# A change to a kernel

A Trainium2 kernel in raw Bass. Each change is traced through the code before it is run; then its result is given, and at the end why.

## The inputs

From the reference program:

~~~python
D_MODEL = 2048
BATCH = 1
SEQ = 256
DEPTH = 1
MIX_WIDTH = D_MODEL
HEAD_DIM = 128
DELTA_WIDTH = MIX_WIDTH // 2
N_DELTA_HEADS = DELTA_WIDTH // HEAD_DIM
DILATED_WIDTH = MIX_WIDTH - DELTA_WIDTH
N_DILATED_HEADS = DILATED_WIDTH // HEAD_DIM
DILATION_PAIRS = ((128, 1), (512, 4), (2048, 16))
N_BRANCH = 3
ATTN_BLOCK = 128
DELTA_CHUNK = 64
SHORT_CONV_WIDTH = 5
FFN_CONV_WIDTH = 3
D_FF = 5632
ROPE_THETA = 500000.0
ROT_DIM = HEAD_DIM // 4
NORM_EPS = 1e-6
NEG_INF = -1e30
PROJ_WIDTH = 4 * DELTA_WIDTH + 4 * N_DELTA_HEADS + 3 * N_BRANCH * DILATED_WIDTH
CTX_LEN = 256
GRID_W = 64
W_BRANCH = D_MODEL // 2
NA_HEADS = 16
NA_HEAD_DIM = W_BRANCH // NA_HEADS
NA_WIN_H = 8
NA_WIN_W = 16
POOL_WINDOWS = (2, 4, 8, 16)
POOL_GROUPS = len(POOL_WINDOWS)
POOL_GROUP_DIM = W_BRANCH // POOL_GROUPS
RWKV_HEAD_DIM = 64
RWKV_HEADS = W_BRANCH // RWKV_HEAD_DIM
RWKV_LORA = 64
RMS_EPS = 1e-6
LNX_EPS = 64e-5
NEG_INF_2 = -1e30
D_IN = int(sum(IN_SIZES))
def setup_inputs(seed=0):
    out = dict(first_inputs(seed))
    for name, value in second_inputs(seed + 1).items():
        if name != "x":
            out[name + "_2"] = value
    return out
def setup_inputs(seed=0):
    import zlib
    import numpy as np
    out = dict(_drawn_inputs(seed))
    spreads = {}
    factors = {'norm_mix_w': 3.861,
     'delta_norm_w': 6.03,
     'norm_ffn_w': 3.936,
     'norm_final_w': 2.72,
     'norm_g_2': 3.874,
     'b_mod_2': 3.989,
     'na_rpb_2': 200.0,
     'pool_scale_2': 17.894,
     'rw_w2_2': 8.0,
     'rw_k_k_2': 38.0,
     'rw_k_a_2': 4.713,
     'rw_lnx_g_2': 64.0,
     'rw_lnx_b_2': 200.0}
    for name, (base, spread) in spreads.items():
        noise = np.random.default_rng([zlib.crc32(name.encode()), seed]).standard_normal(out[name].shape)
        drawn = base * np.exp(spread * noise) if base else spread * noise
        out[name] = jnp.asarray(drawn.astype(out[name].dtype))
    for name, factor in factors.items():
        out[name] = (out[name] * factor).astype(out[name].dtype)
    return out
~~~

## The kernel

This version passes the check below. Parts that the changes do not touch are left out, as marked.

~~~python
import concourse.bass as bass
from concourse import mybir
import numpy as np
F32 = mybir.dt.float32
FR = mybir.dt.float32r
I32 = mybir.dt.int32
ACT = mybir.ActivationFunctionType
ALU = mybir.AluOpType
AX = mybir.AxisListType
P = 128
D = 2048
KT = D // P
T = 256
TT = T // P
HEADS = 8
DFF = 5632
FT = DFF // P
# ... lines 18 to 20 left out
NBR = 3
# ... lines 22 to 25 left out
WT = 8
class Chain:
    def __init__(self, eng, sem):
        self.eng, self.sem, self.n, self.it, self.per = eng, sem, 0, None, 0
    def enter(self, it, per):
        self.it, self.per, self.base = it, per, self.n
    def leave(self, trips):
        assert self.n - self.base == self.per, (self.sem, "per iteration", self.n - self.base)
        self.n = self.base + self.per * trips
        self.it = None
# ... lines 36 to 39 left out
def at(p, add=0, div=1, mul=1):
    k, it, per = p
    v = (k // div + add) * mul
    return v if it is None else it * (per // div * mul) + v
# ... lines 44 to 85 left out
        lo, hi = np.maximum(t - win // 2, 0), np.minimum(t + win // 2, T)
# ... lines 87 to 92 left out
    for b, (window, dil) in enumerate(((128, 1), (512, 4), (2048, 16))):
# ... lines 94 to 98 left out
def program(nc, a, out):
    base = -(-nc.sbuf_base // 64) * 64
    sems, mem = {}, {}
    def S(name):
        if name not in sems:
            sems[name] = nc.alloc_semaphore(name)
        return sems[name]
    def place(name, kb, shape, dtype=F32):
        mem[name] = nc.alloc_sbuf_tensor_at(name, shape, dtype, offset=base + int(kb * 1024))
        return mem[name]
    cc, ncc = const_columns()
    ring = place("ring", 0, [P, 2, KT * P])
    w_hi = place("w_hi", 16, [P, 2, KT * P], FR)
    w_lo = place("w_lo", 32, [P, 2, KT * P], FR)
# ... lines 113 to 139 left out
    mixed = place("mixed", W0 + 16, [P, KT, T])
# ... lines 141 to 156 left out
    sq = place("sq", I0, [P, KT, T])
# ... lines 158 to 166 stand in the diff
        n += per * trips
    total = n
    def act_split(act, p, w=KT * P):
# ... lines 170 to 173 left out
    def dve_split(dve, p, w=KT * P):
# ... lines 175 to 180 left out
    def tick(eng, split, p, w=KT * P):
        split(eng, ahead(p), w)
    def project(pe, p, rhs, out_ap, tiles=KT):
        s = p[0] % 2
        pe.wait_ge(S("panel_split"), at(p, 3))
        pe.wait_ge(S("proj_read"), at(p, 1))
        for k in range(tiles):
            hi, lo = w_hi[:, s, k * P:(k + 1) * P], w_lo[:, s, k * P:(k + 1) * P]
            xh, xl = rhs(k)
            nc.tensor.matmul(out_ap, hi, xh, start=k == 0, stop=False)
            nc.tensor.matmul(out_ap, hi, xl, start=False, stop=False)
            last = nc.tensor.matmul(out_ap, lo, xh, start=False, stop=k == tiles - 1)
        last.then_inc(S("panel_used"), 1)
    def project2(pe, p, rhs, bank):
# ... lines 195 to 197 left out
        for k in range(KT):
            hi, lo = w_hi[:, s, k * P:(k + 1) * P], w_lo[:, s, k * P:(k + 1) * P]
# ... lines 200 to 206 left out
    pbank = lambda p, n=T: banks[6 + p[0] % 2][:, 0:n]
    bars = {}
    def barrier(eng):
        bars[id(eng)] = bars.get(id(eng), 0) + 1
        eng.drain().then_inc(S("phase_done"), 1)
        eng.wait_ge(S("phase_done"), 4 * bars[id(eng)])
# ... lines 213 to 344 left out
                nc.gpsimd.tensor_tensor(M_[:, h], N_[:, h], bc(C("merge", l)), ALU.mult).then_inc(S("inv_pool"), 1)
    def sg_half(sg, h, add=1):
# ... lines 347 to 362 left out
        act.sem_inc(S("proj_read"), 1)
# ... lines 364 to 469 left out
    def delta_act(act, it):
        for k in range(16):
# ... lines 472 to 481 stand in the diff
                act.wait_ge(S("convolved"), at((k + 1, it, 12)))
                nc.scalar.activation(qkv[:, k, :], qkv[:, k, :], ACT.Silu).then_inc(S("silued"), 1)
# ... lines 484 to 527 left out
    def delta_dve(dve, ch, it):
        ch(nc.vector.memset(raw[:, :, 0:2], 0.0))
        ch(nc.vector.memset(raw[:, :, T + 2:T + 4], 0.0))
        for k in range(16):
            p = (first["delta"] + k, it, 16)
            if k < 12:
# ... lines 534 to 540 stand in the diff
                                                          ALU.mult, ALU.add)
# ... lines 542 to 632 left out
                nc.gpsimd.tensor_tensor(NT[:, d], NT[:, d], bc(C("before", d)), ALU.mult).then_inc(S("nt_ready"), 1)
# ... lines 634 to 671 left out
    def hd(it, u, per, k):
        return at((u * per + k, it, 2 * per))
    def dil_pe(pe, it):
# ... lines 675 to 687 stand in the diff
                    last = nc.tensor.transpose(b4(4 + m // 4)[:, m % 4, :], VC[u][:, b, t * P:(t + 1) * P], C("ident"))
# ... lines 689 to 695 stand in the diff
# ... lines 696 to 698 left out
        def turn_p(u):
            for q in range(TT):
                pe.wait_ge(S("p_ready"), hd(it, u, 2, q + 1))
                for m in range(2 * NBR):
# ... lines 703 to 710 stand in the diff
# ... lines 711 to 801 left out
    def whole_act(act, c, src, sem):
        act.wait_ge(S(sem), c)
        nc.scalar.copy(x_hi[:, :, :], src[:, :, :]).then_inc(S("whole_hi"), 1)
# ... lines 805 to 816 left out
    def add_dve(dve, name, it):
        for k in range(2):
            p = (first[name] + k, it, 2)
            dve.wait_ge(S("panel_used"), at(p, 3))
            xc = x[:, bass.ds(it * 2 + k, 1), :]
            nc.vector.tensor_tensor(xc, pbank(p).rearrange("p (a t) -> p a t", a=1), xc, ALU.add).then_inc(S("proj_read"), 1)
            tick(dve, dve_split, p)
    h_hi = place("h_hi", W0 + 16, [P, FT, T], FR)
# ... lines 825 to 842 stand in the diff
            nc.scalar.copy(h_hi[:, bass.ds(it * 2 + j, 1), :], fcv[:, j, 0:1, :]).then_inc(S("up_hi"), 1)
# ... lines 844 to 850 stand in the diff
                ch(nc.vector.tensor_scalar(fcv[:, j, g, :], fraw[:, j, g, 0:T], w(0), None, ALU.mult))
                ch(nc.vector.scalar_tensor_tensor(fcv[:, j, g, :], fraw[:, j, g, 1:1 + T], w(1), fcv[:, j, g, :],
# ... lines 853 to 858 stand in the diff
            dve.wait_ge(S("up_hi"), at((j + 1, it, 2)))
            nc.vector.tensor_tensor(h_lo[:, bass.ds(it * 2 + j, 1), :], fcv[:, j, 0:1, :],
                                    h_hi[:, bass.ds(it * 2 + j, 1), :].bitcast(F32), ALU.subtract).then_inc(S("h_ready"), 1)
    NC8, NP22 = 8, 22
    def down_pe(pe, it):
        for g in range(NC8 * FT):
# ... lines 865 to 872 left out
            hi, lo = (w[:, s, (g % KT) * P:(g % KT + 1) * P] for w in (w_hi, w_lo))
# ... lines 874 to 887 left out
    def down_dve(dve, it):
        c = 0
        for k in range(NP22):
            tick(dve, dve_split, (first["down"] + k, it, NP22))
            while c < NC8 and (c + 1) * FT <= (k + 1) * KT:
                dve.wait_ge(S("down_ready"), at((c + 1, it, NC8)))
                xc = x[:, bass.ds(it * NC8 + c, 1), :]
                nc.vector.tensor_tensor(xc, banks[6 + c % 2][:, 0:T].rearrange("p (a t) -> p a t", a=1), xc,
                                        ALU.add).then_inc(S("down_read"), 1)
                c += 1
    small2 = place("small2", 87.3125, [P, 480])
    s2 = lambda at_, n: small2[:, at_:at_ + n]
# ... lines 900 to 915 stand in the diff
    m_lo = place("m_lo", 124, [P, KT, T], FR)
    xc = place("xc", 140, [P, KT, T])
# ... lines 918 to 947 stand in the diff
# ... lines 948 to 984 left out
# ... lines 985 to 997 stand in the diff
                    nc.tensor.matmul(banks[2 * h + q][:, :], NAQ[u][r, q * P:(q + 1) * P], NAK[u][r, :],
                                     start=True, stop=True).then_inc(S("n_scored"), 1)
        def turn_p(u):
            for h in range(2):
                for q in range(TT):
                    pe.wait_ge(S("np_ready"), hd(it, u, 4, 2 * h + q + 1))
                    for m in range(4):
# ... lines 1005 to 1013 stand in the diff
# ... lines 1014 to 1033 left out
    def na_act(act, it):
# ... lines 1035 to 1041 left out
        def copy_p(u):
            for h in range(2):
                for q in range(TT):
                    act.wait_ge(S("np_turned"), hd(it, u, 4, 2 * h + q + 1))
                    nc.scalar.copy(NPT[:, h, :, q * P:(q + 1) * P], b4(2 * h + q)).then_inc(S("npt_ready"), 1)
        for u in range(2):
            for k in range(4):
# ... lines 1049 to 1055 stand in the diff
                tick(act, act_split, p)
# ... lines 1057 to 1064 left out
    def na_dve(dve, ch, it):
# ... lines 1066 to 1101 left out
        scaled(1)
# ... lines 1103 to 1109 stand in the diff
                v = NBI[u][:, h, :].rearrange("p (d c) -> p d c", d=6)
                last = nc.gpsimd.tensor_tensor(v, v, NCM[:, :].rearrange("p (a c) -> p a c", a=1).to_broadcast([P, 6, GRID]),
# ... lines 1112 to 1120 left out
    def pool_pe(pe, it):
        for k in range(4):
            p = (first["pool"] + k, it, 4)
# ... lines 1124 to 1130 stand in the diff
        last.then_inc(S("u_turned"), 1)
# ... lines 1132 to 1143 left out
    def pool_act(act, it):
        n = at((1, it, 1))
# ... lines 1146 to 1152 stand in the diff
                nc.scalar.activation(PG[:, k - 2, :], pbank(p), ACT.Silu).then_inc(S("proj_read"), 1)
            tick(act, act_split, p)
        act.wait_ge(S("u_turned"), n)
        nc.scalar.copy(PUT[:, :, :], banks[0][:, :].rearrange("p (t c) -> p t c", t=TT)).then_inc(S("utok_ready"), 1)
# ... lines 1157 to 1159 left out
    def pool_dve(dve, it):
# ... lines 1161 to 1163 left out
        dve.wait_ge(S("proj_read"), at((first["pool"] + 3, it, 4), 3))
        for c in range(2):
            last = nc.vector.scalar_tensor_tensor(B24[:, bass.ds(it * 2 + (WT + c), 1), :],
                                                  banks[3 + c][:, 0:T].rearrange("p (a t) -> p a t", a=1),
# ... lines 1168 to 1174 stand in the diff
    RA = place("RA", 196, [P, WT, T])
# ... lines 1176 to 1250 left out
    def rwkv_pe(pe, it):
# ... lines 1252 to 1256 left out
        for tau in range(4):
            sg = (RW + tau, it, 4)
# ... lines 1259 to 1265 stand in the diff
                    for r, b in ((slice(0, 64), 0), (slice(64, 128), 1)):
                        last = nc.tensor.matmul(b4(b)[:, 2 * d + j, :], WA[r, d, j, :], LW[r, tk:tk + P], start=True, stop=True)
            last.then_inc(S("wa_mm"), 1)
            pe.wait_ge(S("tilde_ready"), n4(1, 1))
# ... lines 1270 to 1400 left out
    def rwkv_dve(dve, ch, it):
# ... lines 1402 to 1488 left out
                nc.vector.tensor_tensor(hv(rNT, h), bk(h), mk("before"), ALU.mult).then_inc(S("nt_ready"), 1)
                nc.vector.tensor_tensor(hv(AakT, h), bk(4 + h), mk("before"), ALU.mult).then_inc(S("aak_ready"), 1)
# ... lines 1491 to 1528 left out
            dve.sem_inc(S("sg_free"), 1)
# ... lines 1530 to 1546 left out
        ch(nc.vector.tensor_tensor(Y_[:, :, :], Y_[:, :, :], KDs[:, :, :], ALU.add))
# ... lines 1548 to 1603 stand in the diff
            project(pe, p, lambda t: (m_hi[:, t, :], m_lo[:, t, :]), pbank(p))
    def last_act(act, it):
        for k in range(2):
            p = (first["wout2"] + k, it, 2)
            act.wait_ge(S("proj_read"), at(p, 3))
            tick(act, act_split, p)
    def last_dve(dve, it, k0=0, more=True):
        for k in range(2):
# ... lines 1612 to 1617 left out
            nc.vector.scalar_tensor_tensor(xt, pbank(p).rearrange("p (a t) -> p a t", a=1), gate, xt,
                                           ALU.mult, ALU.add).then_inc(S("proj_read"), 1)
            if more:
                tick(dve, dve_split, p)
# ... lines 1622 to 1628 stand in the diff
            s = p[0] % 2
            sp.wait_ge(S("panel_split"), at(p, 1))
            sp.dma_start(ring[:, s, 0:w], panel).then_inc(S(f"panel_loaded{s}"), 16)
        def one_of(w, i):
            return w[bass.ds(i, 1), :, :].rearrange("a p c -> (a p) c")
# ... lines 1634 to 1642 stand in the diff
            else:
                with sp.Fori(0, trips) as it:
# ... lines 1645 to 1647 left out
    def _(pe):
        pe.sem_inc(S("panel_used"), 2)
# ... lines 1650 to 1660 left out
        with pe.Fori(0, 8) as it:
            add_pe(pe, "wout", it)
        barrier(pe)
# ... lines 1664 to 1680 stand in the diff
# ... lines 1681 to 1697 left out
# ... lines 1698 to 1706 stand in the diff
        barrier(pe)
        norm2_pe(pe, 0, 6)
    @block.scalar
    def _(act):
        act.sem_inc(S("proj_read"), 2)
# ... lines 1712 to 1722 left out
# ... lines 1723 to 1746 stand in the diff
# ... lines 1747 to 1760 left out
        with act.Fori(0, 4) as it:
# ... lines 1762 to 1768 stand in the diff
# ... lines 1769 to 1771 left out
    def _(dve):
        ch = Chain(dve, S("dve_chain"))
        dve.sem_inc(S("panel_split"), 2)
# ... lines 1775 to 1799 left out
# ... lines 1800 to 1810 stand in the diff
        norm_dve(dve, ch, 3, x[:, :, :], x[:, :, :])
        dve.wait_ge(S("normed"), 3)
# ... lines 1813 to 1825 stand in the diff
# ... lines 1826 to 1842 left out
        with dve.Fori(0, 4) as it:
            ch.enter(it, CHAIN["rwkv"])
            rwkv_dve(dve, ch, it)
            ch.leave(4)
# ... lines 1847 to 1856 stand in the diff
        barrier(dve)
        norm2_dve(dve, ch, 6, x[:, :, :], 0, None, None)
        nc.vector.tensor_tensor(sq2[:, :, :], sq2[:, :, :], wide(GF2), ALU.mult).then_inc(S("result"), 1)
# ... lines 1860 to 1866 stand in the diff
        barrier(pool)
# ... lines 1868 to 1870 left out
# ... lines 1871 to 1880 stand in the diff
# ... lines 1881 to 1902 left out
# ... lines 1903 to 1909 stand in the diff
def per_channel(v):
    return np.ascontiguousarray(v.reshape(-1, P).T)
def host_arrays(i):
# ... lines 1913 to 1917 left out
    gates = np.zeros((D, P), np.float32)
# ... lines 1919 to 1949 left out
    o["w_pool"] = np.concatenate([u, g], 1).reshape(16, P, D)
# ... lines 1951 to 1958 stand in the diff
                         for r in range(2)], 0).reshape(P, 8, 2, 6 * GRID).transpose(1, 0, 2, 3)
# ... lines 1960 to 1964 left out
    tiled = lambda v: v.reshape(v.shape[0], -1, P).transpose(2, 1, 0).reshape(P, -1)
    o["small2"] = np.concatenate([
# ... lines 1967 to 1974 stand in the diff
# ... lines 1975 to 1984 left out
~~~

## The check

Each version is built for the chip and then run in the instruction-level simulator with its race detector on. The run must end, and the outputs must be finite and agree with the reference within bounds. A version can fail by a data race, a semaphore race, a deadlock, NaN or inf, wrong values, a read of memory that it has not written, or a refusal by the build. The simulator fills memory that was never written with NaN and refuses most reads of bytes that still belong to an earlier tile. The race detector takes semaphore waits and drains, with what follows from them, as order. Queue order serves between TensorE's matmuls and transposes, except in the row-tile case below; on another engine it does not order a compute instruction's write after an earlier compute instruction's read, whatever the distance. It also counts as data races, when nothing orders them, two engines on one PSUM bank and 32-partition quadrant, reads included; two matmuls from different row tiles of one tiling mode into one bank and quadrant; and two Pool instructions in which different Q7 cores both read or both write the same 16 partitions, the cores being counted from each operand's start partition. A wait on an engine's compute instruction covers its earlier compute instructions. Most reads of SBUF or PSUM bytes last written under another tensor's name are refused, padding included.

## Change 1, to the kernel above

~~~diff
--- before.py
+++ after.py
@@ -158,9 +158,9 @@
     dinv = (NT, N_, A_, AT, B2, B2T, A4, XT, M_)
     banks = [nc.alloc_psum_tensor(f"bank{i}", [P, 512], F32) for i in range(8)]
     b4 = lambda i: banks[i][:, :].rearrange("p (m c) -> p m c", m=4)
-    plan = [("gates", 1, 1), ("delta", 16, 2), ("dil", 18, 4), ("wout", 2, 8), ("up", 2, 44), ("down", 22, 2),
-            ("mod", 2, 24), ("na", 8, 4), ("pool", 4, 4), ("lora", 1, 1), ("kv", 2, 8), ("rg", 2, 8),
-            ("merge", 6, 16), ("wout2", 2, 8)]
+    plan = [("gates", 1, 1), ("delta", 16, 2), ("dil", 18, 4), ("wout", 2, 8), ("up", 6, 22), ("mod", 4, 1), ("down", 22, 2),
+            ("na", 8, 4), ("pool", 4, 4), ("lora", 1, 1), ("kv", 2, 8), ("rg", 2, 8),
+            ("merge", 18, 4), ("wout2", 2, 8)]
     first, n = {}, 0
     for name, per, trips in plan:
         first[name] = n
@@ -472,10 +472,10 @@
             p = (first["delta"] + k, it, 16)
             act.wait_ge(S("panel_used"), at(p, 3))
             if k < 12:
-                act.wait_ge(S("delta_done"), at((0, it, 1)))
+                act.wait_ge(S("delta_done"), 1 + at((0, it, 1)))
                 nc.scalar.copy(raw[:, k, 2:2 + T], pbank(p)).then_inc(S("proj_read"), 1)
             else:
-                act.wait_ge(S("delta_done"), at((0, it, 1)))
+                act.wait_ge(S("delta_done"), 1 + at((0, it, 1)))
                 nc.scalar.activation(zg[:, k - 12, :], pbank(p), ACT.Silu).then_inc(S("proj_read"), 1)
             tick(act, act_split, p)
             if k < 12:
@@ -534,7 +534,7 @@
                 dve.wait_ge(S("proj_read"), at(p, 3))
                 w = lambda j: cw_qkv[:, bass.ds(it * 60 + (k * 5 + j), 1)]
                 if k == 0:
-                    dve.wait_ge(S("delta_done"), at((0, it, 1)))
+                    dve.wait_ge(S("delta_done"), 1 + at((0, it, 1)))
                 ch(nc.vector.tensor_scalar(qkv[:, k, :], raw[:, k, 0:T], w(0), None, ALU.mult))
                 for j in range(1, 5):
                     last = nc.vector.scalar_tensor_tensor(qkv[:, k, :], raw[:, k, j:j + T], w(j), qkv[:, k, :],
@@ -675,13 +675,13 @@
         def turn(u, b):
             pe.wait_ge(S("proj_read"), at((first["dil"] + u * 9 + 3 * b + 1, it, 18), 3))
             pe.wait_ge(S("roped"), hd(it, u, 3, b))
-            pe.wait_ge(S("vtok_ready"), hd(it, u, 1, 0))
+            pe.wait_ge(S("vtok_ready"), 1 + hd(it, u, 1, 0))
             nc.tensor.matmul(banks[5][0:64, :], C("turn", 0, 64)[0:32, :], QK[u][0:32, 2 * b:2 * b + 2, :],
                              start=True, stop=True).then_inc(S("turned"), 1)
         def v_rows(u):
             pe.wait_ge(S("proj_read"), at((first["dil"] + u * 9 + 8, it, 18), 3))
             pe.wait_ge(S("roped"), hd(it, u, 3, 3))
-            pe.wait_ge(S("dil_out"), hd(it, u, 1, 0))
+            pe.wait_ge(S("dil_out"), 1 + hd(it, u, 1, 0))
             for b in range(NBR):
                 for t in range(TT):
                     m = 2 * b + t
@@ -689,7 +689,7 @@
             last.then_inc(S("v_turned"), 1)
         def scores(u):
             pe.wait_ge(S("roped"), hd(it, u, 3, 3))
-            pe.wait_ge(S("pt_ready"), hd(it, u, 2, 0))
+            pe.wait_ge(S("pt_ready"), 1 + hd(it, u, 2, 0))
             for q in range(TT):
                 for b in range(NBR):
                     last = nc.tensor.matmul(banks[2 * q + b // 2][:, (b % 2) * T:(b % 2 + 1) * T],
@@ -703,8 +703,8 @@
                     last = nc.tensor.transpose(b4(2 * q + m // 4)[:, m % 4, :], Sc[u][:, q, m * P:(m + 1) * P], C("ident"))
                 last.then_inc(S("p_turned"), 1)
         def mix(u):
-            pe.wait_ge(S("pt_ready"), hd(it, u, 2, 2))
-            pe.wait_ge(S("vtok_ready"), hd(it, u, 1, 1))
+            pe.wait_ge(S("pt_ready"), 1 + hd(it, u, 2, 2))
+            pe.wait_ge(S("vtok_ready"), 1 + hd(it, u, 1, 1))
             for m in range(2 * NBR):
                 last = nc.tensor.matmul(banks[4][:, 0:T], VT[u][:, m // 2, m % 2, :], PT[u][:, m, :],
                                         start=m == 0, stop=m == 2 * NBR - 1)
@@ -825,18 +825,42 @@
     h_lo = place("h_lo", W0 + 60, [P, FT, T], FR)
     fraw = place("fraw", W0 + 104, [P, 2, 2, T + 2])
     fcv = place("fcv", W0 + 108.25, [P, 2, 2, T])
+    cond_in = place("cond_in", 204.5, [P, 2 * KT])
+    CC = cond_in[:, :].rearrange("p (k c) -> p k c", c=2)
+    c_hi = place("c_hi", 204.75, [P, KT, 2], FR)
+    c_lo = place("c_lo", 205, [P, KT, 2], FR)
+    MOD = place("MOD", 206.5, [P, 3 * KT, 2])
+    UP = (0, 1, 3, 4)
+    def cond_act(act):
+        act.wait_ge(S("cond_loaded"), 16)
+        nc.scalar.activation(CC, CC, ACT.Silu).then_inc(S("cond"), 1)
+        act.wait_ge(S("cond"), 1)
+        nc.scalar.copy(c_hi[:, :, :], CC).then_inc(S("cond"), 1)
+    def cond_dve(dve):
+        dve.wait_ge(S("cond"), 2)
+        nc.vector.tensor_tensor(c_lo[:, :, :], CC, c_hi[:, :, :].bitcast(F32), ALU.subtract).then_inc(S("cond_split"), 1)
+    def mod_pe(pe, p):
+        project(pe, p, lambda t: (c_hi[:, t, :], c_lo[:, t, :]), pbank(p, 2))
+    def mod_act(act, p, row):
+        act.wait_ge(S("panel_used"), at(p, 3))
+        nc.scalar.copy(MOD[:, row, :], pbank(p, 2).rearrange("p (a c) -> p a c", a=1)).then_inc(S("proj_read"), 1)
+        tick(act, act_split, p)
     def up_pe(pe, it):
-        for k in range(4):
-            p = (first["up"] + k, it, 4)
-            project(pe, p, rhs_x, pbank(p))
+        for k in range(6):
+            p = (first["up"] + k, it, 6)
+            if k in UP:
+                project(pe, p, rhs_x, pbank(p))
+            else:
+                mod_pe(pe, p)
     def up_act(act, it):
         for j in range(2):
             for g in range(2):
-                p = (first["up"] + 2 * j + g, it, 4)
+                p = (first["up"] + UP[2 * j + g], it, 6)
                 act.wait_ge(S("panel_used"), at(p, 3))
-                act.wait_ge(S("h_ready"), at((j, it, 2)))
+                act.wait_ge(S("h_ready"), 1 + at((j, it, 2)))
                 nc.scalar.copy(fraw[:, j, g, 1:1 + T], pbank(p)).then_inc(S("proj_read"), 1)
                 tick(act, act_split, p)
+            mod_act(act, (first["up"] + UP[2 * j + 1] + 1, it, 6), bass.ds(it * 2 + j, 1))
             act.wait_ge(S("up_conv"), at((2 * j + 1, it, 4)))
             nc.scalar.activation(fcv[:, j, 0, :], fcv[:, j, 0, :], ACT.Silu).then_inc(S("up_silu"), 1)
             act.wait_ge(S("up_prod"), at((j + 1, it, 2)))
@@ -844,7 +868,7 @@
     def up_dve(dve, ch, it):
         for j in range(2):
             for g in range(2):
-                p = (first["up"] + 2 * j + g, it, 4)
+                p = (first["up"] + UP[2 * j + g], it, 6)
                 tick(dve, dve_split, p)
                 dve.wait_ge(S("proj_read"), at(p, 3))
                 w = lambda c: cw_ffn[:, bass.ds(it * 12 + (j * 6 + g * 3 + c), 1)]
@@ -853,6 +877,7 @@
                                                   ALU.mult, ALU.add))
                 nc.vector.scalar_tensor_tensor(fcv[:, j, g, :], fraw[:, j, g, 2:2 + T], w(2), fcv[:, j, g, :],
                                                ALU.mult, ALU.add).then_inc(S("up_conv"), 1)
+            tick(dve, dve_split, (first["up"] + UP[2 * j + 1] + 1, it, 6))
             dve.wait_ge(S("up_silu"), at((j + 1, it, 2)))
             dve.wait_ge(S("up_conv"), at((2 * j + 2, it, 4)))
             nc.vector.tensor_tensor(fcv[:, j, 0, :], fcv[:, j, 0, :], fcv[:, j, 1, :], ALU.mult).then_inc(S("up_prod"), 1)
@@ -900,16 +925,12 @@
     G2, BM, GF2, PSC = s2(0, 16), s2(16, 48), s2(64, 16), s2(80, 8)
     MU, W0P, A0P = s2(88, 24), s2(112, 16), s2(128, 16)
     KKP, KAP, RKP, LGP, LBP = (s2(144 + 8 * k, 8) for k in range(5))
-    CC = s2(184, 32).rearrange("p (k c) -> p k c", c=2)
-    MOD = s2(216, 96).rearrange("p (k c) -> p k c", c=2)
     GSC = s2(312, 32).rearrange("p (c k) -> p c k", c=2)
     MUI, MUH = s2(344, 24), s2(368, 24)
     KAI = s2(392, 8)
     NST = s2(400, 24)
     ELc = s2(424, 8).rearrange("p (d j c) -> p d j c", d=2, j=2)
     PAR = s2(440, 32)
-    c_hi = place("c_hi", 91, [P, KT, 2], FR)
-    c_lo = place("c_lo", 91.25, [P, KT, 2], FR)
     k_hi = place("k_hi", 108, [P, KT, T], FR)
     k_lo = place("k_lo", 124, [P, KT, T], FR)
     m_hi = place("m_hi", 108, [P, KT, T], FR)
@@ -918,30 +939,6 @@
     B24 = place("B24", 140, [P, 3 * WT, T])
     sq2 = place("sq2", 168, [P, KT, T])
     rstd2 = place("rstd2", 184, [P, T])
-    def cond_act(act):
-        act.wait_ge(S("block2_loaded"), 32)
-        nc.scalar.activation(CC, CC, ACT.Silu).then_inc(S("cond"), 1)
-        act.wait_ge(S("cond"), 1)
-        nc.scalar.copy(c_hi[:, :, :], CC).then_inc(S("cond"), 1)
-    def cond_dve(dve):
-        dve.wait_ge(S("cond"), 2)
-        nc.vector.tensor_tensor(c_lo[:, :, :], CC, c_hi[:, :, :].bitcast(F32), ALU.subtract).then_inc(S("cond_split"), 1)
-    def mod_pe(pe, it):
-        for k in range(2):
-            p = (first["mod"] + k, it, 2)
-            project(pe, p, lambda t: (c_hi[:, t, :], c_lo[:, t, :]), pbank(p, 2))
-    def mod_act(act, it):
-        for k in range(2):
-            p = (first["mod"] + k, it, 2)
-            act.wait_ge(S("proj_read"), at(p, 3))
-            tick(act, act_split, p)
-    def mod_dve(dve, it):
-        for k in range(2):
-            p = (first["mod"] + k, it, 2)
-            dve.wait_ge(S("panel_used"), at(p, 3))
-            nc.vector.tensor_scalar(MOD[:, bass.ds(it * 2 + k, 1), :], pbank(p, 2).rearrange("p (a c) -> p a c", a=1),
-                                    BM[:, bass.ds(it * 2 + k, 1)], None, ALU.add).then_inc(S("proj_read"), 1)
-            tick(dve, dve_split, p)
     def norm2_pe(pe, c, src_sem_count):
         pe.wait_ge(S("sq_ready"), src_sem_count)
         for k in range(KT):
@@ -985,13 +982,13 @@
     def na_pe(pe, it):
         def v_rows(u):
             pe.wait_ge(S("proj_read"), at((first["na"] + u * 4 + 2, it, 8), 3))
-            pe.wait_ge(S("nvt_ready"), hd(it, u, 1, 0))
+            pe.wait_ge(S("nvt_ready"), 1 + hd(it, u, 1, 0))
             for t in range(4):
                 last = nc.tensor.transpose(b4(4)[:, t, :], NAV[u][:, t * P:(t + 1) * P], C("ident"))
             last.then_inc(S("nv_turned"), 1)
         def scores(u):
             pe.wait_ge(S("proj_read"), at((first["na"] + u * 4 + 2, it, 8), 3))
-            pe.wait_ge(S("npt_ready"), hd(it, u, 4, 0))
+            pe.wait_ge(S("npt_ready"), 1 + hd(it, u, 4, 0))
             for h in range(2):
                 for q in range(TT):
                     r = slice(64 * h, 64 * h + 64)
@@ -1005,9 +1002,9 @@
                         last = nc.tensor.transpose(b4(2 * h + q)[:, m, :], NSc[:, h, q, m * P:(m + 1) * P], C("ident"))
                     last.then_inc(S("np_turned"), 1)
         def mix(u):
-            pe.wait_ge(S("npt_ready"), hd(it, u, 4, 4))
-            pe.wait_ge(S("nvt_ready"), hd(it, u, 1, 1))
-            pe.wait_ge(S("na_out"), hd(it, u, 1, 0))
+            pe.wait_ge(S("npt_ready"), 1 + hd(it, u, 4, 4))
+            pe.wait_ge(S("nvt_ready"), 1 + hd(it, u, 1, 1))
+            pe.wait_ge(S("na_out"), 1 + hd(it, u, 1, 0))
             for h in range(2):
                 for m in range(4):
                     last = nc.tensor.matmul(banks[5][64 * h:64 * h + 64, 0:T], NVT[u][:, m, 64 * h:64 * h + 64],
@@ -1049,7 +1046,7 @@
                 p = (first["na"] + u * 4 + k, it, 8)
                 act.wait_ge(S("panel_used"), at(p, 3))
                 if k == 3:
-                    act.wait_ge(S("na_out"), at((u, it, 2)))
+                    act.wait_ge(S("na_out"), 1 + at((u, it, 2)))
                     nc.scalar.activation(NAG[u][:, :], pbank(p), ACT.Silu).then_inc(S("proj_read"), 1)
                 else:
                     nc.scalar.copy((NAQ, NAK, NAV)[k][u][:, :], pbank(p, (T, 2 * T, 2 * T)[k])).then_inc(S("proj_read"), 1)
@@ -1103,7 +1100,7 @@
         put(1)
     def na_pool(pool, it):
         for u in range(2):
-            pool.wait_ge(S("na_out"), at((0, it, 2)))
+            pool.wait_ge(S("na_out"), 1 + at((0, it, 2)))
             pool.dma_start(NBI[u][:, :, :], a["rpb"][bass.ds(it * 2 + u, 1), :, :, :].rearrange("a p h c -> (a p) h c")).then_inc(S(f"bias_loaded{u}"), 16)
             pool.wait_ge(S(f"bias_loaded{u}"), at((1, it, 1), 0, 1, 16))
             for h in range(2):
@@ -1124,7 +1121,7 @@
             project(pe, p, rhs_x, pbank(p))
         n = at((1, it, 1))
         pe.wait_ge(S("proj_read"), at((first["pool"] + 1, it, 4), 3))
-        pe.wait_ge(S("pool_out"), at((0, it, 1)))
+        pe.wait_ge(S("pool_out"), 1 + at((0, it, 1)))
         for c in range(2):
             for t in range(TT):
                 last = nc.tensor.transpose(banks[0][:, t * T + c * P:t * T + (c + 1) * P], PU[:, c, t * P:(t + 1) * P], C("ident"))
@@ -1146,7 +1143,7 @@
         for k in range(4):
             p = (first["pool"] + k, it, 4)
             act.wait_ge(S("panel_used"), at(p, 3))
-            act.wait_ge(S("pool_out"), at((0, it, 1)))
+            act.wait_ge(S("pool_out"), 1 + at((0, it, 1)))
             if k < 2:
                 nc.scalar.copy(PU[:, k, :], pbank(p)).then_inc(S("proj_read"), 1)
             else:
@@ -1168,7 +1165,7 @@
                                                   PSC[:, bass.ds(it * 2 + c, 1)], PG[:, c:c + 1, :], ALU.mult, ALU.mult)
         last.then_inc(S("pool_out"), 1)
     def pool_pool(pool, it):
-        pool.wait_ge(S("pool_out"), at((0, it, 1)))
+        pool.wait_ge(S("pool_out"), 1 + at((0, it, 1)))
         nc.gpsimd.tensor_copy(PW[:, :, :].rearrange("p (a t) c -> p a t c", a=1), PWA[:, bass.ds(it, 1), :, :]).then_inc(S("pw_ready"), 1)
     KA = place("KA", 164, [P, WT, 2 * T])
     VA = place("VA", 180, [P, WT, 2 * T])
@@ -1259,7 +1256,7 @@
             n4 = lambda k, per: at((tau * per + k, it, 4 * per))
             pe.wait_ge(S("wa_ready"), at((1, it, 1), mul=16))
             pe.wait_ge(S("r_features"), n(1, 1))
-            pe.wait_ge(S("sg_free"), n4(0, 1))
+            pe.wait_ge(S("sg_free"), 1 + n4(0, 1))
             for d in range(2):
                 for j in range(2):
                     tk = r_tok(d, tau)
@@ -1548,56 +1545,73 @@
         g = B24[:, bass.ds(it * 2 + 2 * WT, 2), :]
         nc.vector.tensor_tensor(g, g, Y_[:, :, :], ALU.mult).then_inc(S("rwkv_done"), 1)
     def rwkv_pool(pool, it):
-        pool.wait_ge(S("rwkv_done"), at((0, it, 1)))
+        pool.wait_ge(S("rwkv_done"), 1 + at((0, it, 1)))
         pool.dma_start(WA[:, :, :, :], a["w2a2"][bass.ds(it, 1), :, :].rearrange("a p (d j c) -> (a p) d j c", d=2, j=2)).then_inc(S("wa_ready"), 16)
         for tau in range(4):
             inv_pool(pool, (RW + tau, it, 4), rinv)
     b_hi = place("b_hi", 164, [P, 3 * WT, T], FR)
     b_lo = place("b_lo", 140, [P, 3 * WT, T], FR)
-    GL = place("GL", 188, [P, 3, T])
-    MG = place("MG", 191, [P, 1, T])
-    MT_ = place("MT_", 192, [P, 1, T])
+    GL = place("GL", 188, [P, 2, 2, T])
+    MG = place("MG", 192, [P, 2, T])
+    MT_ = place("MT_", 194, [P, 2, T])
+    wbank = lambda p: banks[6 + p[0] % 2][:, :].rearrange("p (o t) -> p o t", o=2)
+    def branch_pe(pe, p, b):
+        s = p[0] % 2
+        pe.wait_ge(S("panel_split"), at(p, 3))
+        pe.wait_ge(S("proj_read"), at(p, 1))
+        for o in range(2):
+            for k in range(WT):
+                c = (o * WT + k) * P
+                hi, lo = w_hi[:, s, c:c + P], w_lo[:, s, c:c + P]
+                xh, xl = b_hi[:, b * WT + k, :], b_lo[:, b * WT + k, :]
+                nc.tensor.matmul(wbank(p)[:, o, :], hi, xh, start=k == 0, stop=False)
+                nc.tensor.matmul(wbank(p)[:, o, :], hi, xl, start=False, stop=False)
+                last = nc.tensor.matmul(wbank(p)[:, o, :], lo, xh, start=False, stop=k == WT - 1)
+        last.then_inc(S("panel_used"), 1)
     def merge_pe(pe, it):
-        for b in range(NBR):
-            p = (first["merge"] + 2 * b, it, 6)
-            project(pe, p, rhs_x, pbank(p))
-            p = (first["merge"] + 2 * b + 1, it, 6)
-            project(pe, p, lambda k: (b_hi[:, b * WT + k, :], b_lo[:, b * WT + k, :]), pbank(p), WT)
+        for k in range(18):
+            p = (first["merge"] + k, it, 18)
+            if k % 3 < 2:
+                project(pe, p, rhs_x, pbank(p))
+            else:
+                branch_pe(pe, p, k // 3 % NBR)
     def merge_act(act, it):
-        for k in range(6):
-            p = (first["merge"] + k, it, 6)
-            w = (KT if k % 2 == 0 or k == 5 else WT) * P
-            if k % 2 == 0:
+        for k in range(18):
+            p = (first["merge"] + k, it, 18)
+            step_ = k // 3
+            if k % 3 < 2:
                 act.wait_ge(S("panel_used"), at(p, 3))
-                act.wait_ge(S("merge_step"), at((k // 2, it, 3)))
-                nc.scalar.activation(GL[:, k // 2, :], pbank(p), ACT.Sigmoid).then_inc(S("proj_read"), 1)
+                if k % 3 == 0:
+                    act.wait_ge(S("merge_step"), 1 + at((step_, it, 6)))
+                nc.scalar.activation(GL[:, step_ % 2, k % 3, :], pbank(p), ACT.Sigmoid).then_inc(S("proj_read"), 1)
+                tick(act, act_split, p)
             else:
+                tick(act, act_split, p)
                 act.wait_ge(S("proj_read"), at(p, 3))
-            tick(act, act_split, p, w)
-        act.wait_ge(S("merge_step"), at((3, it, 3)))
-        nc.scalar.copy(m_hi[:, bass.ds(it, 1), :], MG[:, :, :]).then_inc(S("merge_hi"), 1)
+            if k % 9 == 8:
+                act.wait_ge(S("merge_step"), 2 + at((step_ + 1, it, 6)))
+                nc.scalar.copy(m_hi[:, bass.ds(it * 4 + k // 9 * 2, 2), :], MG[:, :, :]).then_inc(S("merge_hi"), 1)
     def merge_dve(dve, ch, it):
-        for k in range(6):
-            p = (first["merge"] + k, it, 6)
-            w = (KT if k % 2 == 0 or k == 5 else WT) * P
-            if k % 2 == 1:
+        for k in range(18):
+            p = (first["merge"] + k, it, 18)
+            if k % 3 == 2:
                 dve.wait_ge(S("panel_used"), at(p, 3))
                 dve.wait_ge(S("proj_read"), at(p, 2))
-                g = GL[:, k // 2:k // 2 + 1, :]
-                ps = pbank(p).rearrange("p (a t) -> p a t", a=1)
-                if k == 1:
-                    nc.vector.tensor_tensor(MG[:, :, :], ps, g, ALU.mult).then_inc(S("proj_read"), 1)
-                    dve.wait_ge(S("proj_read"), at(p, 3))
-                else:
-                    nc.vector.tensor_tensor(MT_[:, :, :], ps, g, ALU.mult).then_inc(S("proj_read"), 1)
-                    dve.wait_ge(S("proj_read"), at(p, 3))
+                g = GL[:, k // 3 % 2]
+                o = MG if k % 9 == 2 else MT_
+                nc.vector.tensor_tensor(o[:, :, :], wbank(p), g, ALU.mult).then_inc(S("proj_read"), 1)
+                dve.wait_ge(S("proj_read"), at(p, 3))
+                if k % 9 > 2:
                     ch(nc.vector.tensor_tensor(MG[:, :, :], MG[:, :, :], MT_[:, :, :], ALU.add))
                 dve.sem_inc(S("merge_step"), 1)
-            tick(dve, dve_split, p, w)
-        dve.wait_ge(S("merge_hi"), at((1, it, 1)))
-        nc.vector.tensor_tensor(m_lo[:, bass.ds(it, 1), :], MG[:, :, :], m_hi[:, bass.ds(it, 1), :].bitcast(F32),
-                                ALU.subtract).then_inc(S("merge_lo"), 1)
-        dve.wait_ge(S("merge_lo"), at((1, it, 1)))
+            tick(dve, dve_split, p)
+            if k % 9 == 8:
+                n = at((k // 9 + 1, it, 2))
+                ds = bass.ds(it * 4 + k // 9 * 2, 2)
+                dve.wait_ge(S("merge_hi"), n)
+                nc.vector.tensor_tensor(m_lo[:, ds, :], MG[:, :, :], m_hi[:, ds, :].bitcast(F32),
+                                        ALU.subtract).then_inc(S("merge_lo"), 1)
+                dve.wait_ge(S("merge_lo"), n)
     def last_pe(pe, it, k0=0):
         for k in range(2):
             p = (first["wout2"] + k0 + k, it, 2)
@@ -1622,7 +1636,7 @@
     block_cm = nc.Block()
     block = block_cm.__enter__()
     src = {"gates": "w_gates", "delta": "w_delta", "dil": "w_dil", "wout": "w_out", "up": "w_up", "down": "w_down",
-           "mod": "w_mod", "na": "w_na", "pool": "w_pool", "lora": "w_lora", "kv": "w_kv", "rg": "w_rg", "wout2": "w_out2"}
+           "na": "w_na", "pool": "w_pool", "lora": "w_lora", "kv": "w_kv", "rg": "w_rg", "wout2": "w_out2"}
     @block.sync
     def _(sp):
         def load(p, panel, w=KT * P):
@@ -1634,9 +1648,17 @@
         for name, per, trips in plan:
             if name == "merge":
                 with sp.Fori(0, trips) as it:
-                    for b in range(NBR):
-                        load((first[name] + 2 * b, it, per), one_of(a["w_logit"], it * NBR + b))
-                        load((first[name] + 2 * b + 1, it, per), one_of(a["w_branch"], it * NBR + b), WT * P)
+                    for k in range(per):
+                        w, i = (a["w_logit"], it * 12 + k // 3 * 2 + k % 3) if k % 3 < 2 else (a["w_branch"], it * 6 + k // 3)
+                        load((first[name] + k, it, per), one_of(w, i))
+            elif name == "up":
+                with sp.Fori(0, trips) as it:
+                    for k in range(per):
+                        w, i = (a["w_up"], it * 4 + UP.index(k)) if k in UP else (a["w_mod"], it * 2 + k // 3)
+                        load((first[name] + k, it, per), one_of(w, i))
+            elif name == "mod":
+                for k in range(per):
+                    load((first[name] + k, None, 0), a["w_mod"][3 * KT - per + k, :, :])
             elif trips == 1:
                 for k in range(per):
                     load((first[name] + k, None, 0), a[src[name]][k, :, :])
@@ -1664,17 +1686,16 @@
         norm_pe(pe, 2)
         pe.wait_ge(S("xsplit"), 2)
         barrier(pe)
+        pe.wait_ge(S("cond_split"), 1)
         with pe.Fori(0, 22) as it:
             up_pe(pe, it)
-        pe.wait_ge(S("h_ready"), FT)
+        for k in range(4):
+            mod_pe(pe, (first["mod"] + k, None, 0))
+        pe.wait_ge(S("h_ready"), 1 + FT)
         with pe.Fori(0, 2) as it:
             down_pe(pe, it)
         barrier(pe)
         norm_pe(pe, 3)
-        barrier(pe)
-        pe.wait_ge(S("cond_split"), 1)
-        with pe.Fori(0, 24) as it:
-            mod_pe(pe, it)
         barrier(pe)
         norm2_pe(pe, 0, 4)
         norm2_pe(pe, 1, 5)
@@ -1698,9 +1719,9 @@
         barrier(pe)
         pe.wait_ge(S("spilled"), 96)
         pe.wait_ge(S("whole_ready"), 2)
-        with pe.Fori(0, 16) as it:
+        with pe.Fori(0, 4) as it:
             merge_pe(pe, it)
-        pe.wait_ge(S("merge_lo"), KT)
+        pe.wait_ge(S("merge_lo"), KT // 2)
         with pe.Fori(0, 7) as it:
             last_pe(pe, it)
         last_pe(pe, None, 14)
@@ -1723,24 +1744,25 @@
         angles_act(act)
         with act.Fori(0, 4) as it:
             dil_act(act, it)
-        whole_act(act, HEADS, mixed, "dil_out")
+        whole_act(act, 1 + HEADS, mixed, "dil_out")
         with act.Fori(0, 8) as it:
             add_act(act, "wout", it)
         barrier(act)
         norm_act(act, 2, x[:, :, :])
         gain_act(act, 2, sq, g_ffn)
         barrier(act)
+        cond_act(act)
         with act.Fori(0, 22) as it:
             up_act(act, it)
+        for k in range(4):
+            mod_act(act, (first["mod"] + k, None, 0), slice(3 * KT - 4 + k, 3 * KT - 3 + k))
+        act.wait_ge(S("proj_read"), first["down"] + 2)
+        act.sem_inc(S("down_read"), 2)
         act.sem_inc(S("proj_read"), 2 * NP22)
         with act.Fori(0, 2) as it:
             down_act(act, it)
         barrier(act)
         norm_act(act, 3, x[:, :, :])
-        barrier(act)
-        cond_act(act)
-        with act.Fori(0, 24) as it:
-            mod_act(act, it)
         barrier(act)
         norm2_act(act, 4, x[:, :, :], 0, x_hi)
         norm2_act(act, 5, xc[:, :, :], 1, k_hi)
@@ -1762,7 +1784,7 @@
             rwkv_act(act, it)
         barrier(act)
         nc.scalar.copy(b_hi[:, :, :], B24[:, :, :]).then_inc(S("whole_hi"), 1)
-        with act.Fori(0, 16) as it:
+        with act.Fori(0, 4) as it:
             merge_act(act, it)
         with act.Fori(0, 7) as it:
             last_act(act, it)
@@ -1800,11 +1822,13 @@
         barrier(dve)
         ch(nc.vector.memset(fraw[:, :, :, 0:1], 0.0))
         ch(nc.vector.memset(fraw[:, :, :, T + 1:T + 2], 0.0))
+        cond_dve(dve)
         with dve.Fori(0, 22) as it:
             ch.enter(it, CHAIN["up"])
             up_dve(dve, ch, it)
             ch.leave(22)
-        dve.sem_inc(S("down_read"), 2)
+        for k in range(4):
+            tick(dve, dve_split, (first["mod"] + k, None, 0))
         with dve.Fori(0, 2) as it:
             down_dve(dve, it)
         barrier(dve)
@@ -1813,13 +1837,10 @@
         wide = lambda g: g.rearrange("p (k a) -> p k a", a=1).to_broadcast([P, KT, T])
         ch(nc.vector.tensor_tensor(x[:, :, :], x[:, :, :], wide(g_fin), ALU.mult))
         barrier(dve)
-        cond_dve(dve)
-        with dve.Fori(0, 24) as it:
-            mod_dve(dve, it)
-        dve.wait_ge(S("proj_read"), first["na"] + 2)
+        dve.wait_ge(S("block2_loaded"), 32)
+        ch(nc.vector.tensor_tensor(MOD[:, :, :], MOD[:, :, :], BM.rearrange("p (k a) -> p k a", a=1).to_broadcast([P, 3 * KT, 2]), ALU.add))
         for c in range(2):
             ch(nc.vector.scalar_tensor_tensor(GSC[:, c], MOD[:, KT:2 * KT, c], 1.0, G2, ALU.add, ALU.mult))
-        barrier(dve)
         norm2_dve(dve, ch, 4, x[:, :, :], 0, x_hi, x_lo)
         dve.wait_ge(S("block2_loaded"), 32)
         norm2_dve(dve, ch, 5, xc[:, :, :], 1, k_hi, k_lo)
@@ -1847,10 +1868,11 @@
         barrier(dve)
         dve.wait_ge(S("whole_hi"), 2)
         nc.vector.tensor_tensor(b_lo[:, :, :], B24[:, :, :], b_hi[:, :, :].bitcast(F32), ALU.subtract).then_inc(S("whole_ready"), 1)
-        with dve.Fori(0, 16) as it:
+        dve.sem_inc(S("merge_step"), 2)
+        with dve.Fori(0, 4) as it:
             ch.enter(it, CHAIN["merge"])
             merge_dve(dve, ch, it)
-            ch.leave(16)
+            ch.leave(4)
         with dve.Fori(0, 7) as it:
             last_dve(dve, it)
         last_dve(dve, None, 14, False)
@@ -1860,7 +1882,11 @@
     @block.gpsimd
     def _(pool):
         load_first(pool)
+        for name in ("delta_done", "h_ready", "na_out", "pool_out", "sg_free", "rwkv_done",
+                     "dil_out", "vtok_ready", "pt_ready", "nvt_ready", "npt_ready"):
+            pool.sem_inc(S(name), 1)
         pool.dma_start(x[:, :, :], a["x"]).then_inc(S("x_loaded"), 16)
+        pool.dma_start(cond_in[:, :], a["cond"]).then_inc(S("cond_loaded"), 16)
         barrier(pool)
         with pool.Fori(0, 2) as it:
             delta_pool(pool, it)
@@ -1871,10 +1897,9 @@
         barrier(pool)
         barrier(pool)
         barrier(pool)
-        pool.dma_start(small2[:, 0:216], a["small2"]).then_inc(S("block2_loaded"), 16)
+        pool.dma_start(small2[:, 0:184], a["small2"]).then_inc(S("block2_loaded"), 16)
         pool.dma_start(xc[:, :, :], a["ctx"]).then_inc(S("block2_loaded"), 16)
         pool.wait_ge(S("block2_loaded"), 32)
-        barrier(pool)
         barrier(pool)
         pool.dma_start(NCM[:, :], a["near"]).then_inc(S("tables_loaded"), 16)
         pool.wait_ge(S("tables_loaded"), 16)
@@ -1903,7 +1928,7 @@
         pool.dma_start(out, sq2[:, :, :]).then_inc(S("stored"), 16)
         pool.wait_ge(S("stored"), 16)
     block_cm.__exit__(None, None, None)
-CHAIN = {"delta": 64, "dil": 18, "up": 8, "na": 24, "rwkv": 68, "merge": 2}
+CHAIN = {"delta": 64, "dil": 18, "up": 8, "na": 24, "rwkv": 68, "merge": 4}
 def panels(w):
     k, c = w.shape
     return np.ascontiguousarray(w.reshape(k // P, P, c // P, P).transpose(2, 1, 0, 3)).reshape(c // P, P, k)
@@ -1951,8 +1976,9 @@
     o["w_rg"] = zip4(part(6), part(9))
     o["w_kv"] = zip4(part(7), part(8))
     o["w_lora"] = w[10 * WT:10 * WT + 1]
-    o["w_logit"] = w[10 * WT + 1:].reshape(NBR, KT, P, D).transpose(1, 0, 2, 3).reshape(-1, P, D)
-    o["w_branch"] = np.stack([panels(i["w_branch_2"][0, b]) for b in range(NBR)], 1).reshape(-1, P, WT * P)
+    o["w_logit"] = w[10 * WT + 1:].reshape(NBR, KT // 2, 2, P, D).transpose(1, 0, 2, 3, 4).reshape(-1, P, D)
+    q = np.stack([panels(i["w_branch_2"][0, b]) for b in range(NBR)], 0).reshape(NBR, KT // 2, 2, P, WT * P)
+    o["w_branch"] = q.transpose(1, 0, 3, 2, 4).reshape(-1, P, D)
     o["w_out2"] = panels(i["w_out_2"][0])
     rpb = np.pad(i["na_rpb_2"][0], ((0, 0), (0, 0), (GRID - WIN, GRID - WIN)))
     o["rpb"] = np.stack([np.stack([rpb[:, 5 - r:11 - r, GRID - 1 - c:2 * GRID - 1 - c] for c in range(GRID)], 0)
@@ -1967,8 +1993,8 @@
         per_channel(i["norm_g_2"][0]), per_channel(i["b_mod_2"][0]), per_channel(i["final_g_2"]),
         per_channel(i["pool_scale_2"][0]), tiled(i["rw_mu_2"][0]), tiled(i["rw_w0_2"][0]), tiled(i["rw_a0_2"][0]),
         per_channel(i["rw_k_k_2"][0]), per_channel(i["rw_k_a_2"][0]), per_channel(i["rw_r_k_2"][0].reshape(-1)),
-        per_channel(i["rw_lnx_g_2"][0]), per_channel(i["rw_lnx_b_2"][0]),
-        tiled(np.stack([i["c_2"][0], i["c_ctx_2"]]))], 1)
+        per_channel(i["rw_lnx_g_2"][0]), per_channel(i["rw_lnx_b_2"][0])], 1)
+    o["cond"] = tiled(np.stack([i["c_2"][0], i["c_ctx_2"]]))
     return {k: np.ascontiguousarray(v) for k, v in o.items()}
 def kernel(**inputs):
     import concourse.bacc as bacc
~~~

### Trace

1. Hunks, in order.
 - `plan`: `up` becomes 6×22, `mod` 4×1 sits before `down`, `merge` becomes 18×4.
 - `delta_done`, `vtok_ready`, `dil_out`, `pt_ready`, `h_ready`, `nvt_ready`, `npt_ready`, `na_out`, `pool_out`, `sg_free`, `rwkv_done`: waits gain 1, and Pool adds a credit of 1 each.
 - New `cond_in`, `c_hi`, `c_lo`, `MOD` at 204.5, 204.75, 205 and 206.5 KiB. `mod_*` works per panel inside `up_*`, and four more panels follow.
 - `small2` loads 184 columns; `cond` is its own input.
 - `GL`, `MG`, `MT_` grow; `wbank` and `branch_pe` put two outputs in one bank; `merge_*` are rewritten.
 - The load order changes, and one barrier goes from each engine.
 - `down_read` credit moves from DVE to ACT. `BM` is added on DVE after norm 3.
 - `merge_step` gets a credit of 2. Host arrays `w_logit` and `w_branch` are repacked.

2. Panel numbers. gates 0, delta 1, dil 33, wout 105, up 121, mod 253, down 257, na 301, pool 333, lora 349, kv 350, rg 366, merge 382, wout2 454, total 470. Before, `down` began at 209 and `na` at 301. `down` stays odd, and 6 and 18 are even, so `p[0] % 2` holds over trips. The last `last_act` trip reaches panel 467, which two ahead is 469, the final one. The distance of `ahead` is left out; two slots suggest 2.

3. Do the modulation panels cover 48 rows? `it * 2 + k // 3` with k = 2 and 5 gives 0 and 1 at it=0, 20 and 21 at it=10, 42 and 43 at it=21. The tail loads `3 * KT - per + k` = 44..47 and writes `slice(3 * KT - 4 + k, ...)`, the same rows. ACT's row `it * 2 + j` agrees, since `UP[2 * j + 1] + 1` is 2 and 5. `w_up` uses `UP.index(k)` = 0..3.

4. Can `up` lock? DVE ticks 0, 1, 2, 3, 4, 5 in order, and so does ACT. `mod_act` of panel 2 waits for PE, which needs the split of panel 2 (ticked at 0) and `proj_read` of panel 0. DVE's tick of 2 needs ACT's tick in `mod_act`, which comes before ACT's wait on `up_conv`. DVE then waits `up_silu`, which needs only a conv already issued. No cycle. The chain has 2×2×2 = 8 calls, equal to `CHAIN["up"]`.

5. Handover to `down`. ACT waits `proj_read` ≥ 257+2 = 259: credit 2 plus panels 0..256. Its own last MOD copies are thus complete before `sem_inc(S("down_read"), 2)` and the 44 added to `proj_read`. Had DVE kept the credit right after its `up` loop, ahead of the four new ticks, PE could write bank 6 under a MOD read; the moved credit closes this, provided that PE's `down_read` wait in the left-out lines is as before. Afterwards `proj_read` is 303, and `na` panel 301 needs 302.

6. The condition vector. Pool loads `cond_in`; ACT waits `cond_loaded` 16, applies Silu, waits `cond` 1, then copies `c_hi`. DVE waits 2 and writes `c_lo`; PE waits `cond_split` 1. `tiled` gives 32 columns in (k, c) order, as CC views them. The remaining `small2` fields end at 144+40 = 184, matching the DMA.

7. Do the new places collide? `mixed` at W0+16 and `k_hi` at 108 suggest W0 = 92; then `fcv` ends at 92+108.25+4 = 204.25, below 204.5. `RA` ends at 204. `cond_in` ends at 204.625, `c_hi` at 204.875, `c_lo` at 205.125, `MOD` at 206.875. The Trainium skill's SBUF page leaves about 208 KiB usable. Other tensors above 204 and the base are left out, so the total cannot be formed.

8. Removed barrier. PE, ACT, DVE and Pool each lose exactly one, so multiples of 4 still meet. What did it guard? It stood after GSC and before norm2. `GSC` and `MOD` are now written through `ch` before `norm2_dve` on the same engine; an ACT use after DVE's normalising step would follow a DVE semaphore, but those lines are left out. ACT lost the `block2_loaded` wait in `cond_act`; DVE now waits 32 before the `BM` addition, so `xc` has landed for ACT too if its use follows a DVE semaphore. The x multiplication by `g_fin` precedes the barrier that remains before norm2. The NCM load stays after the barrier that follows norm2, so it does not run beside the GSC arithmetic, which uses `small2` and MOD.

9. The removed `proj_read` wait on DVE guarded its own MOD writes. ACT writes MOD now, and later barriers with drains order them before the `BM` addition. That addition has shapes [P,48,2] and a broadcast [P,48,1], which agree.

10. Credits. Pool's increments precede its first barrier; the other counts start in later phases. `h_ready`: first need is 1, last `1 + FT` = 45 after 44 increments. `na_out` at it=3: mix u=1 asks 1+7 = 8, reached by seven outputs. `whole_act` asks 1+8. Could a printed wait lack its +1? None of the printed ones does; left-out users are unchanged or cannot be checked.

11. Merge indices. Logit panel `it * 12 + k // 3 * 2 + k % 3` equals pair·6 + b·2 + o, as the host transpose stores. Branch `it * 6 + k // 3` is pair·3 + b, with `(o * WT + k) * P` matching (P, 2, 1024). At it=3, k=17 this gives 23 of 24 panels, and logit k=16 gives 36+10+1 = 47 of 48.

12. PSUM. Both halves of `wbank` use `start=True` in turn. Does the second clear lose the first sum? The PSUM page of the Trainium skill says that the clear touches bits, not data, and the first group is finished by then. Two 256-column halves are 2 KiB, one bank. Reuse waits `proj_read` at p+1.

13. `merge_step`. Step s writes slot s % 2 and needs steps up to s-2 finished: 2 + (s-1) = s+1, exactly `1 + at((step_, it, 6))`. s=0 asks 1 and has 2; s=23 asks 24, reached after step 21. The `m_hi` copy asks 2+3 at k=8 and 26 at the end, so the MG sum is complete. `sem_inc` is a sequencer operation, but before it DVE waits `proj_read` p+3 or goes through `ch`. MG is rewritten at k%9==2 after `merge_hi` and `merge_lo`. `merge_lo` totals 8 = `KT // 2`. There are 4 chain calls: k = 5, 8, 14, 17.

14. ACT ticks a branch panel before waiting `proj_read`, whereas before it waited first. Might it overwrite `w_hi` while PE still reads that slot? The body of `act_split` is left out. PE's opening `sem_inc(S("panel_used"), 2)` has a use only if the split itself waits `panel_used` at p+1, since `at(p, 3)` waits need no credit. That indicates the slot is guarded. `proj_read` still alternates in order: DVE waits p+2, and ACT waits p+3 afterwards.

15. Space in merge: `GL` 188–192, `MG` 192–194, `MT_` 194–196, all written before being read; `b_hi` ends at 188. No overlap printed.

16. Weighing: no certain fault was found. The riskiest new access is ACT's early split in merge, indicated safe by the `panel_used` credit; next is MOD's place at 206.5. Forecast: the version should pass.

Verdict before the run: it passes the check (chance of passing: 79 in 100).

### Result

The version passed the check.

## Why change 1 passed

A near version failed with a semaphore race:

~~~text
SemaphoreRace: PE (I-4545) waits for semaphore $108 proj_read >= 259, which can be met by Activation (I-10017) (incremented it to 258), Activation (I-10022) (incremented it to 259) and also by Activation (I-10026) (incremented it to 303): on hardware the wait may pass after either.
~~~

From that version to this one (the hunks that bear on the fault; 10 others are left out):

~~~diff
--- before.py
+++ after.py
@@ -1675,5 +1692,4 @@
         for k in range(4):
             mod_pe(pe, (first["mod"] + k, None, 0))
-        pe.wait_ge(S("proj_read"), first["down"] + 2)
         pe.wait_ge(S("h_ready"), 1 + FT)
         with pe.Fori(0, 2) as it:
@@ -1741,4 +1757,6 @@
         for k in range(4):
             mod_act(act, (first["mod"] + k, None, 0), slice(3 * KT - 4 + k, 3 * KT - 3 + k))
+        act.wait_ge(S("proj_read"), first["down"] + 2)
+        act.sem_inc(S("down_read"), 2)
         act.sem_inc(S("proj_read"), 2 * NP22)
         with act.Fori(0, 2) as it:
@@ -1812,5 +1830,4 @@
         for k in range(4):
             tick(dve, dve_split, (first["mod"] + k, None, 0))
-        dve.sem_inc(S("down_read"), 2)
         with dve.Fori(0, 2) as it:
             down_dve(dve, it)
~~~

The weak place is the handover from the modulation panels to `down`. ACT's `act.sem_inc(S("proj_read"), 2 * NP22)` adds 44 at once, and `down` reuses banks 6 and 7, from which ACT copies `MOD`. The near version had PE run `pe.wait_ge(S("proj_read"), first["down"] + 2)`, that is 257 + 2 = 259, while ACT added 44 after its own copies with nothing making it await PE's wait or the completion of those copies. The message shows this: Activation brought the count to 258, then 259, then 303 = 259 + 44, so PE's wait could be met by the bulk increment as well. The rule behind the message: a wait races when an increment that it did not count can meet it and is ordered neither after the wait nor after the increments that the wait counted.

Here ACT itself runs `act.wait_ge(S("proj_read"), first["down"] + 2)` before the bulk increment, so that wait is over before 303. `act.sem_inc(S("down_read"), 2)`, taken from DVE, comes after it and carries the same fact to PE. PE's last earlier `proj_read` wait, 257 for panel 256, is safe too: ACT's copy of that panel awaits `panel_used`, which PE increments after that wait. PE's `down_read` wait itself is left out of print. Ten other hunks of the near diff are left out, but the message names only this handover.

On a chip. No chip run of this version is shown, and a pass in the simulator leaves that open.

The trace in hindsight. Step 5 decided it: it found the ACT wait and the moved credit and counted 259, 303 and 302 correctly. It gave the bank reuse as the danger, but did not name the semaphore race that a PE-side wait meets.

Step 14 is false in "`at(p, 3)` waits need no credit": for panel 0 that wait asks 3, which is the credit of 2 plus one use. Its inference about the split falls with it; `act_split` is left out.

Steps 2 and 4 rest on a guessed distance of `ahead`, step 7 on a guessed W0, and step 8 partly on unseen `norm2` lines. The pass settles, for the simulator, the early split, the placements, the removed barrier and the credits.

To carry over. When a bulk increment follows per-item increments of one semaphore, check that every wait on the earlier values is ordered before it, or that it is ordered after the increments that the wait counts. A wait on the incrementing engine, followed by a credit on another semaphore, achieves that here.
